# A change to a kernel

A Trainium2 kernel in Tile for eight cores. Each change is traced through the code before it is run; then its result is given, and at the end why.

## The inputs

From the reference program:

~~~python
D_MODEL = 1024
BATCH = 1
SEQ = 512
DEPTH = 1
D_MIX = D_MODEL
C_CONV = D_MIX // 2
C_POOL = D_MIX - C_CONV
CONV_HEADS = 8
CONV_WIDTH = 31
POOL_WINDOWS = (2, 4, 8, 16)
N_POOL_GROUPS = len(POOL_WINDOWS)
POOL_GROUP = C_POOL // N_POOL_GROUPS
D_IN = 2 * C_CONV + C_POOL
D_FF = ((8 * D_MODEL // 3 + 255) // 256) * 256
RMS_EPS = 1e-6
LN_EPS = 1e-5
DEPTH_2 = 2
CHUNK = 64
Q_BLOCK = 128
N_A_LAYERS = DEPTH_2 // 2
N_B_LAYERS = DEPTH_2 - N_A_LAYERS
HEAD_DIM = 64
FOX_HEADS = D_MODEL // HEAD_DIM
DIFF_HEADS = D_MODEL // (2 * HEAD_DIM)
DIFF_V_DIM = 2 * HEAD_DIM
D_FF_2 = 2816
CONV_WIDTH_2 = 3
ROPE_THETA = 10000.0
RMS_EPS_2 = 1e-5
DN_ALPHA = (2 * DEPTH_2) ** 0.25
DN_BETA = (8 * DEPTH_2) ** -0.25
_drawn_inputs = setup_float32
def setup_float32(seed=0):
    out = dict(first_inputs(seed))
    for name, value in second_inputs(seed + 1).items():
        if name != "x":
            out[name + "_2"] = value
    return out
def setup_float32(seed=0):
    import zlib
    import numpy as np
    out = dict(_drawn_inputs(seed))
    spreads = {}
    factors = {'b_in': 5.846, 'ln_b': 5.491, 'b_subln_g_2': 8.0, 'ffn_conv_b_2': 6.331}
    for name, (base, spread) in spreads.items():
        noise = np.random.default_rng([zlib.crc32(name.encode()), seed]).standard_normal(out[name].shape)
        drawn = base * np.exp(spread * noise) if base else spread * noise
        out[name] = __import__('jax').numpy.asarray(drawn.astype(out[name].dtype))
    for name, factor in factors.items():
        out[name] = (out[name] * factor).astype(out[name].dtype)
    return out
def setup_inputs():
    return {k: jnp.asarray(v).astype(jnp.bfloat16) for k, v in setup_float32(0).items()}
~~~

## The kernel

This version passes the check below. Parts that the changes do not touch are left out, as marked.

~~~python
import math
import ml_dtypes
import numpy as np
import concourse.bass as bass
from concourse import mybir
BF = mybir.dt.bfloat16
F32 = mybir.dt.float32
I32 = mybir.dt.int32
A = mybir.AluOpType
ACT = mybir.ActivationFunctionType
AX = mybir.AxisListType
GROUPS = [list(range(8))]
# ... lines 13 to 18 left out
def input_shard_spec():
    return {
        "w_gate": (None, None, ALL),
# ... lines 22 to 28 left out
def _const_pack():
    p = np.arange(128)
    ident = np.eye(128)
# ... lines 32 to 36 left out
    ones_c = np.full((128, 128), 1.0 / 512)
# ... lines 38 to 40 left out
    rep = np.tile(np.eye(64), (2, 1))
    first = np.concatenate([ident, ones_d, ones_c, rep], axis=1).astype(ml_dtypes.bfloat16)
# ... lines 43 to 56 left out
def kernel(tc, ins, outs):
    nc = tc.nc
    pid = nc.sync.partition_id()
# ... lines 60 to 68 left out
    with ExitStack() as es:
        wp = es.enter_context(tc.sbuf_pool(name="weights", bufs=1))
        ap = es.enter_context(tc.sbuf_pool(name="acts", bufs=1))
        sp = es.enter_context(tc.sbuf_pool(name="small", bufs=2))
        mixer = ExitStack()
        pm = es.enter_context(tc.psum_pool(name="pm", bufs=5))
        pt = es.enter_context(tc.psum_pool(name="pt", bufs=2))
        pst = es.enter_context(tc.psum_pool(name="pst", bufs=1))
        xp = mixer.enter_context(tc.sbuf_pool(name="mixer", bufs=1))
        ld = nc.sync.dma_start
        es.enter_context(tc.manual_schedule())
        x = ins["x"][0]
        ldp = nc.gpsimd.dma_start
        xin = xp.tile([128, 4, 1024], BF, name="xin")
        for t in range(2):
            ld(out=xin[:, t, :], in_=x[t * 128:(t + 1) * 128, :])
        warm = wp.tile([128, 1], F32, name="warm")
        nc.vector.memset(warm[:], 0.0)
        warm2 = wp.tile([128, 1], F32, name="warm2")
# ... lines 88 to 105 stand in the diff
        for two in range(2):
            ldp(out=rowa[0:15, two * 64:two * 64 + 64], in_=wd2[:, two, bass.ds(pidg * 64, 64)])
        ldp(out=rowa[15:16, 0:64], in_=wdw[30:31, bass.ds(pidg * 64, 64)])
        bi = ins["b_in"][0].rearrange("(s a p) -> a s p", s=3, a=8)
        for two in range(2):
            ldp(out=rowa[16:19, two * 64:two * 64 + 64], in_=bi[bass.ds(pidg, 1)].rearrange("o s p -> (o s) p"))
        ldp(out=rowa[19:20, 0:64], in_=ins["b_dw"][0].rearrange("(a p) -> a p", p=64)[bass.ds(pidg, 1)])
        sel = xp.tile([128, 8], F32, name="sel")
        ld(out=sel[:], in_=c_sel[bass.ds(pid * 128, 128), :])
        icnt = xp.tile([128, 512], F32, name="icnt")
        ld(out=icnt[64:128, :], in_=c_cnt[bass.ds(pid, 1), :].broadcast_to([64, 512]))
# ... lines 117 to 125 stand in the diff
        row_loads = []
        for name, src, n in [
            ("g_ffn", ins["g_ffn"][0], 8), ("g_final", ins["g_final"][:], 8),
            ("lag", ins["ln_attn_g_2"][:, :].rearrange("a b -> (a b)"), 16), ("lab", ins["ln_attn_b_2"][:, :].rearrange("a b -> (a b)"), 16),
            ("lfg", ins["ln_ffn_g_2"][:, :].rearrange("a b -> (a b)"), 16), ("lfb", ins["ln_ffn_b_2"][:, :].rearrange("a b -> (a b)"), 16),
            ("sub", ins["b_subln_g_2"][0], 1),
        ]:
            row_loads.append((nrow, n, src))
            ROW[name] = nrow
            nrow += n
        def load_rows():
            for r, n, src in row_loads:
                ldp(out=rows[r:r + n, :], in_=src.rearrange("(a p) -> a p", p=128))
        def gate(*tiles):
            for t in tiles:
                nc.gpsimd.memset(t, 0.0)
        def alloc_ffn(i, pl):
            return (pl.tile([128, 8, 352], BF, name=f"wg{i}"), pl.tile([128, 8, 352], BF, name=f"wu{i}"),
                    pl.tile([128, 3, 1024], BF, name=f"wd{i}"))
        def load_gu(w, src, half=None):
            gate(w[0:1, 0, 0:1])
            ld(out=w[:], in_=src)
        def load_down(wd, dsrc):
            gate(wd[0:1, 0, 0:1], wd[0:1, 2, 0:1])
            ld(out=wd[:, 0:2, :], in_=dsrc[0:256, :].rearrange("(k p) n -> p k n", p=128))
            ld(out=wd[0:96, 2, :], in_=dsrc[256:352, :])
        kp = lambda t: t.rearrange("(k p) n -> p k n", p=128)
        fwi = ins["ffn_w_in_2"]
        def gusrc(l, part):
            return kp(fwi[l])[:, :, bass.ds(pid * 352 + 2816 * part, 352)]
        ffn_w = [alloc_ffn(0, wp)]
        awi = kp(ins["a_w_in_2"][0])
# ... lines 158 to 165 left out
        wao = wp.tile([128, 1024], BF, name="wao")
        crow = wp.tile([16, 352], BF, name="crow")
        def load_fox():
            gate(wq[0:1, 0, 0:1])
            ld(out=wq[:], in_=awi[:, :, bass.ds(pid * 128, 128)])
            ld(out=wk[:], in_=awi[:, :, bass.ds(pid * 128 + 1024, 128)])
            ld(out=wv[:], in_=awi[:, :, bass.ds(pid * 128 + 2048, 128)])
            ld(out=wao[:], in_=ins["a_w_out_2"][0])
        def load_misc():
            ld(out=wf[:], in_=awi[:, :, bass.ds(pid * 2 + 3072, 2)])
            ld(out=bfx[0:64, :], in_=ins["a_b_f_2"][0:1, 1:2].broadcast_to([64, 1]))
            ld(out=bfx[64:128, :], in_=ins["a_b_f_2"][0:1, 0:1].broadcast_to([64, 1]))
            ld(out=cr[:], in_=c_rest[:, :].rearrange("p (a b) -> p a b", a=3))
            ld(out=cc_[:], in_=c_cols[:, :])
        def load_crow():
            for l in range(2):
                for part in range(2):
# ... lines 183 to 196 stand in the diff
            s[axis] = n
            return u.to_broadcast(s)
        def rs_seed(yi, xv):
            V.tensor_scalar(yi, xv.bitcast(I32), -0.5, RS_SEED, op0=A.mult, op1=A.add)
        def rs_steps(y, t, xv):
            return [
                lambda: V.tensor_tensor(t, y, y, A.mult),
                lambda: V.tensor_tensor(t, t, xv, A.mult),
                lambda: V.scalar_tensor_tensor(t, t, -RS_A, t, op0=A.add, op1=A.mult),
                lambda: V.scalar_tensor_tensor(y, t, RS_B, y, op0=A.add, op1=A.mult),
            ]
        def rsqrt(xv, n, parts=128, between=lambda: None):
            yi = sp.tile([128, n], I32, name="rs_y", tag=f"rs_y{n}")
            rs_seed(yi[:parts], xv)
            between()
            y = yi[:parts].bitcast(F32)
            t = sp.tile([128, n], F32, name="rs_t", tag=f"rs_t{n}")
            for f in rs_steps(y, t[:parts], xv):
                f()
                between()
            return y
        col = wp.tile([128, nrow], F32, name="col")
        cv = lambda name, n, off=0: col[:, ROW[name] + off:ROW[name] + off + n]
# ... lines 220 to 225 left out
        def scatter(src, h):
            dst = ap.tile([128, 256], BF, name=f"R{h}", tag=f"R{h}")
            with tc.collective(replica_groups=GROUPS, shared_outs=[dst[:]], shared_ins=[src], sems=1, stream=f"s{h}") as c:
                inc = c.remote_dma_broadcast_einops(dst[:], src, remote_sem=c.sems[0], reduce="R p S f -> S p f", op=A.add)
                c.wait_inc(c.sems[0], inc, acquire=[dst[:]], acquire_for_writing=[src])
            return dst
        def project(h, w, rhs, ksizes, hook=lambda: None):
            src = ap.tile([128, 8, 256], BF, name=f"src{h}", tag=f"src{h}")
            po = [pm.tile([128, 2, 256], F32, name="po", tag="mm") for _ in range(4)]
            last = len(ksizes) - 1
            for i, kn in enumerate(ksizes):
                if i == last:
                    hook()
                for dm in range(8):
                    nc.tensor.matmul(po[dm // 2][:, dm % 2, :], w(i, kn, dm), rhs(i, kn), start=(i == 0 and dm % 2 == 0), stop=(i == last and dm % 2 == 1))
            for d2 in range(4):
                o = src[:, :, d2 * 64:(d2 + 1) * 64].rearrange("p s (j t) -> p s j t", j=2)
                i_ = po[d2][:].rearrange("p j (s t) -> p s j t", s=8)
                if d2 % 2 == 0:
                    nc.scalar.copy(o, i_)
                else:
                    V.tensor_copy(o, i_)
            return scatter(src[:], h)
        ccol = wp.tile([128, 3, 16], F32, name="ccol")
        def pre_conv():
            crp = pt.tile([128, 3, 16], BF, name="crp", tag="pt")
            nc.gpsimd.memset(ccol[:], 0.0)
            for m, (o, n) in enumerate(FM):
                nc.tensor.transpose(crp[:n, m, :], crow[:, o:o + n], ident[0:16, 0:16])
            nc.scalar.copy(ccol[:, 0:2, :], crp[:, 0:2, :])
            nc.scalar.copy(ccol[0:96, 2, :], crp[0:96, 2, :])
        f2 = lambda t: t.rearrange("p a b -> p (a b)")
        act1 = nc.scalar.activation
        xT = xp.tile([128, 8, 512], BF, name="xT")
        CU = xp.tile([128, 544], BF, name="CU")
        PU = xp.tile([128, 544], BF, name="PU")
        nc.gpsimd.memset(CU[:, 0:30], 0.0)
# ... lines 263 to 272 stand in the diff
            cap = pt.tile([128, 8], BF, name="cag", tag="pt")
# ... lines 274 to 318 stand in the diff
            if i == 1:
                ZP[h] = (pm.tile([128, 2, 256], F32, name="zag", tag="mm"), pm.tile([128, 256], F32, name="zpp", tag="mm"))
# ... lines 321 to 357 stand in the diff
        res = [wp.tile([128, 8, 32], F32, name=f"res{h}") for h in range(2)]
        G = [None, None]
        def finish(h, R, ln, g, b, done):
# ... lines 361 to 367 stand in the diff
            var = sp.tile([128, 32], F32, name="var", tag="var32")
            yi = sp.tile([128, 32], I32, name="rs_y", tag="rs_y32")
            t = sp.tile([128, 32], F32, name="rs_t", tag="rs_t32")
            y = yi[:].bitcast(F32)
            r = res[h]
            keep = R is None
            P = nc.gpsimd
            def add():
                if keep:
                    pass
                elif ln:
                    V.scalar_tensor_tensor(f2(r[:]), f2(r[:]), ALPHA, R[:], op0=A.mult, op1=A.add)
                else:
                    V.tensor_tensor(r[:], r[:], R[:].rearrange("p (c t) -> p c t", c=8), A.add)
                nc.scalar.activation(st[:, :, 0, :], r[:], ACT.Square)
                if ln:
                    V.tensor_copy(st[:, :, 1, :], r[:])
# ... lines 385 to 403 stand in the diff
                rs_seed(yi[:], var[:])
            def result():
                yb = ap.tile([128, 8, 32], BF, name=f"yb{h}", tag=f"yb{h}")
                if ln:
                    V.tensor_tensor(d[:], d[:], bc(y, 8, 1), A.mult)
                    V.tensor_tensor(yb[:], d[:], bc(b, 32), A.add)
                else:
                    V.tensor_tensor(yb[:], d[:], bc(y, 8, 1), A.mult)
                done(h, yb)
                if done is not to_gather:
                    pass
                elif ln:
                    P.tensor_tensor(r[:], d[:], bc(b, 32), A.add)
                elif not keep:
                    P.tensor_tensor(r[:], d[:], bc(y, 8, 1), A.mult)
            return [add, stats, center] + ([square, var1, var2] if ln else []) + [guess] + rs_steps(y, t[:], var[:]) + [result]
# ... lines 420 to 535 stand in the diff
        ffn_w.append(alloc_ffn(1, lp))
        ffn_w.append(alloc_ffn(2, lp))
        bq = kp(ins["b_w_q_2"][0])
        kvw = kp(ins["kv_w_2"][:, :])
        wq2 = lp.tile([128, 8, 2, 64], BF, name="wq2")
        wk2 = lp.tile([128, 8, 2, 64], BF, name="wk2")
        wv2 = lp.tile([128, 8, 128], BF, name="wv2")
        trig = lp.tile([128, 2, 512], F32, name="trig")
        lamt = lp.tile([128, 256], BF, name="lamt")
        wbo = lp.tile([128, 1024], BF, name="wbo")
        def load_diff():
            gate(wk2[0:1, 0, 0, 0:1], wv2[0:1, 0, 0:1], wq2[0:1, 0, 0, 0:1])
            for i in range(2):
                ld(out=wk2[:, :, i, :], in_=kvw[:, :, bass.ds(pid * 64 + 512 * i, 64)])
            ld(out=wv2[:], in_=kvw[:, :, bass.ds(pid * 128 + 1024, 128)])
            for i in range(2):
                ld(out=wq2[:, :, i, :], in_=bq[:, :, bass.ds(pid * 64 + 512 * i, 64)])
        def load_diff2():
            gate(trig[0:1, 0, 0:1], wbo[0:1, 0:1])
            ld(out=trig[:], in_=c_trig[:, :, :])
            ld(out=lamt[:], in_=ins["b_lambda_2"][:, :, :].rearrange("a b c -> a (b c)").broadcast_to([128, 256]))
            ld(out=wbo[:], in_=ins["b_w_out_2"][0])
        def emit(h, yb):
            tp = pt.tile([128, 2, 128], BF, name="fin", tag="pt")
            for q in range(4):
                for j in range(2):
                    nc.tensor.transpose(tp[32 * q:32 * q + 32, j, :], yb[:, 2 * q + j, :], ident, tile_position=(0, 32 * q))
            fo = ap.tile([128, 256], BF, name=f"fo{h}", tag=f"fo{h}")
            V.tensor_copy(fo[:], tp[:].rearrange("p a b -> p (a b)"))
            og = gather(fo[:], h, "o")
            for q in range(4):
                dst = outs[0][0][h * 256:(h + 1) * 256, q * 256:(q + 1) * 256].rearrange("(r t) d -> t r d", t=32)
                ld(out=dst, in_=og[32 * q:32 * q + 32, :, :])
# ... lines 569 to 571 left out
        def hook(n=1):
            for _ in range(n):
                if pending:
                    pending.pop(0)()
        def drain():
            while pending:
                hook()
        def ffn(i, h, conv=None):
            wg, wu, wd = ffn_w[i]
            Gh = G[h]
            hm = ap.tile([128, 3, 256], BF, name=f"hm{h}", tag=f"hm{h}")
            def up(m):
                o, n = FM[m]
                pg = pm.tile([128, 2, 256], F32, name="pg", tag="mm")
                for j, w in enumerate((wg, wu)):
# ... lines 587 to 589 left out
                if conv is not None:
                    nc.scalar.copy(conv[0][:n, m, :, 2 + 256 * h:258 + 256 * h], pg[:n])
                return pg
            def conv3(m, pg):
# ... lines 594 to 597 left out
                cg = pm.tile([128, 2, 256], F32, name="cg", tag="mm")
# ... lines 599 to 602 left out
            def silu(m, cg):
                n = FM[m][1]
                s = sp.tile([128, 256], BF, name="sg", tag="sg", bufs=3)
                if conv is None:
                    nc.scalar.activation(s[:n], cg[:n, 0, :], ACT.Silu)
                else:
                    nc.scalar.activation(s[:n], cg[:n, 0, :], ACT.Silu, bias=ccol[:n, m, conv[1] * 8 + 3:conv[1] * 8 + 4])
                return s
            def mul(m, cg, s):
                n = FM[m][1]
                if conv is None:
                    V.tensor_tensor(hm[:n, m, :], s[:n], cg[:n, 1, :], A.mult)
                else:
                    c = conv[1] * 8 + 7
                    V.scalar_tensor_tensor(hm[:n, m, :], cg[:n, 1, :], ccol[:n, m, c:c + 1], s[:n], op0=A.add, op1=A.mult)
# ... lines 618 to 620 left out
            c0 = conv3(0, p0)
            s0 = silu(0, c0)
# ... lines 623 to 625 left out
            mul(0, c0, s0)
            c1 = conv3(1, p1)
            s1 = silu(1, c1)
            hook(4)
            mul(1, c1, s1)
# ... lines 631 to 633 left out
            mul(2, c2, s2)
            return project(h, lambda i_, kn, dm: wd[:kn, i_, dm * 128:(dm + 1) * 128], lambda i_, kn: hm[:kn, i_, :], [n for _, n in FM], drain)
# ... lines 636 to 641 left out
        def pre_fox():
# ... lines 643 to 646 left out
            nc.scalar.copy(QA[0][64:128, :], selc[64:128].to_broadcast([64, 512]))
            nc.scalar.copy(QA[1][0:64, :], selc[0:64].to_broadcast([64, 512]))
            nc.scalar.copy(wfx[:, :, 0:64], wf[:, :, 1:2].to_broadcast([128, 8, 64]))
            nc.scalar.copy(wfx[:, :, 64:128], wf[:, :, 0:1].to_broadcast([128, 8, 64]))
# ... lines 651 to 653 left out
        def proj(w, Gh, tag="mm"):
            p = pm.tile([128, 256], F32, name="pj", tag=tag)
# ... lines 656 to 658 left out
        def vtrans(vt, dst, h):
            tp = pt.tile([128, 256], BF, name="vtp", tag="pt")
            for tt in range(2):
                nc.tensor.transpose(tp[:, tt * 128:(tt + 1) * 128], vt[:, tt * 128:(tt + 1) * 128], ident)
            nc.scalar.copy(dst(slice(2 * h, 2 * h + 2)), tp[:].rearrange("p (a b) -> p a b", a=2))
        def out_t(O, OT, eng):
            tp = pt.tile([128, 2, 128], BF, name="otp", tag="pt")
            for a in range(2):
                nc.tensor.transpose(tp[:, a, :], O[:, a, :], ident)
            eng(OT[:], tp[:].rearrange("p a b -> p (a b)"))
        def scores(lhsT, rhs, mask, qt):
            n = (qt + 1) * 128
            S = pm.tile([128, 512], F32, name="S", tag="mm")
            if n > 128:
                nc.tensor.matmul(S[:, 0:n - 128], lhsT, rhs(slice(0, n - 128)), start=True, stop=True)
            nc.tensor.matmul(S[:, n - 128:n], lhsT, rhs(slice(n - 128, n)), start=True, stop=False)
            nc.tensor.matmul(S[:, n - 128:n], ident, mask, start=False, stop=True)
# ... lines 676 to 682 left out
        def attend(h, Q, K, mask, pv, post, mid, early):
            units = [(qt, i) for qt in (2 * h, 2 * h + 1) for i in range(2)]
            S, ST, Dn, PT = {}, {}, {}, {}
            def s(u):
                qt, i = units[u]
                S[u] = scores(Q(i, slice(qt * 128, (qt + 1) * 128)), lambda c: K(i, c), mask, qt)
            def kq(u):
                qt, i = units[u]
                ST[u] = pm.tile([128, 512], F32, name="ST", tag="mm")
                for kt in range(qt + 1):
                    nc.tensor.matmul(ST[u][:, kt * 128:(kt + 1) * 128], K(i, slice(kt * 128, (kt + 1) * 128)),
                                     Q(i, slice(qt * 128, (qt + 1) * 128)), start=(kt == 0), stop=False)
                nc.tensor.matmul(ST[u][:, qt * 128:(qt + 1) * 128], mask, ident, start=False, stop=False)
            def mx(u):
                Dn[u] = sp.tile([128, 128], BF, name="Dn", bufs=4)
                V.tensor_scalar(Dn[u][:], ident, rowmax(S[u], units[u][0])[:], None, op0=A.mult)
            def fin(u):
                n = (units[u][0] + 1) * 128
                nc.tensor.matmul(ST[u][:, 0:n].rearrange("p (a b) -> p a b", b=128), ones1[:], bc(Dn[u][:], n // 128, 1), start=False, stop=True)
# ... lines 702 to 708 left out
            mx(0)
            mid()
            mx(1)
# ... lines 712 to 716 left out
            mx(2)
# ... lines 718 to 721 left out
            mx(3)
# ... lines 723 to 735 left out
        def fox(h):
            Gh = G[h]
            hs = slice(h * 256, (h + 1) * 256)
            pf = proj(lambda k: wfx[:, k, :], Gh)
            spl = sp.tile([128, 256], F32, name="spl")
            nc.scalar.activation(spl[:], pf[:], ACT.Softplus, scale=-1.0, bias=bff[:])
            table(ACT.Exp)
            pq = proj(lambda k: wq[:, k, :], Gh)
            V.tensor_tensor_scan(Cc[:, hs], ones512[:, 0:256], spl[:], 0.0 if h == 0 else Cc[:, 255:256], op0=A.mult, op1=A.subtract)
            for i in range(2):
                r = slice(i * 64, i * 64 + 64)
                o = slice(64 - i * 64, 128 - i * 64)
                nc.scalar.mul(QA[i][r, hs], pq[r, :], 0.125)
                V.tensor_copy(KA[i][o, hs], Cc[o, hs])
                lo = slice(96 - i * 64, 97 - i * 64)
                V.tensor_tensor(KA[i][lo, hs], Cc[lo, hs], KA[i][lo, hs], A.subtract)
            pk = proj(lambda k: wk[:, k, :], Gh)
            for i in range(2):
                r = slice(i * 64, i * 64 + 64)
                nc.scalar.copy(KA[i][r, hs], pk[r, :])
# ... lines 756 to 758 left out
            def values():
                pv = proj(lambda k: wv[:, k, :], Gh)
                vt = sp.tile([128, 256], BF, name="vt")
                nc.scalar.copy(vt[:], pv[:])
                tp = pt.tile([128, 2, 2, 64], BF, name="vtp", tag="pt")
                for tt in range(2):
                    nc.tensor.transpose(tp[:, tt].rearrange("p a b -> p (a b)"), vt[:, tt * 128:(tt + 1) * 128], ident)
                nc.scalar.copy(Vt[:, 2 * h:2 * h + 2, :, 0:64], tp[:])
            def pv_(u, unit, PT):
                qt, i = unit
                if u == 0:
                    po[0] = pm.tile([128, 4, 65], F32, name="pO", tag="mm")
                for kt in range(qt + 1):
                    nc.tensor.matmul(po[0][:, u, :], PT[:, kt * 128:(kt + 1) * 128], Vt[:, kt, i, 0:65], start=(kt == 0), stop=(kt == qt))
            def post(a):
# ... lines 774 to 776 left out
                V.tensor_tensor(O[:, a], p[:, :, 0:64], bc(rl[:], 64), A.mult)
            attend(h, lambda i, c: QA[i][:, c], lambda i, c: KA[i][:, c], causal, pv_, post, values, False)
            table(ACT.Silu if h else ACT.Softplus)
            drain()
            out_t(O[:].rearrange("p a b c -> p a (b c)"), OT, nc.scalar.copy)
            return project(h, lambda i_, kn, dm: wao[:, dm * 128:(dm + 1) * 128], lambda i_, kn: OT[:], [128])
        U = lp.tile([128, 3, 2, 514], BF, name="U")
        Dg = [lp.tile([128, 3, 8, 128], BF, name=f"Dg{l}") for l in range(2)]
        def diag(l):
            for m in range(3):
                for j in range(2):
                    for q in range(3):
                        c = l * 8 + j * 4 + q
                        V.tensor_scalar(Dg[l][:, m, j * 4 + q, :], ident, ccol[:, m, c:c + 1], None, op0=A.mult)
# ... lines 791 to 794 left out
        def pre_diff():
# ... lines 796 to 800 left out
            V.tensor_reduce(ls[:], lt[:], axis=AX.X, op=A.add)
            nc.scalar.activation(ls[:], ls[:], ACT.Exp)
            V.scalar_tensor_tensor(nlam[:], ls[:, 1:2], -LAM0, ls[:, 0:1], op0=A.add, op1=A.subtract)
            V.tensor_single_scalar(subg[:], cv("sub", 1), 1.0 - LAM0, op=A.mult)
        Vb = lp.tile([128, 4, 130], BF, name="Vb")
        def rope(p, h, scale, o, eng):
            hs = slice(h * 256, (h + 1) * 256)
            raw = sp.tile([128, 256], BF, name="raw")
            nc.scalar.mul(raw[:], p[:], scale)
            t1 = sp.tile([128, 256], F32, name="t1")
            V.scalar_tensor_tensor(t1[:], p[:], scale, trig[:, 0, hs], op0=A.mult, op1=A.mult)
            def second():
                ps = pm.tile([128, 256], F32, name="psw", tag="mm")
                nc.tensor.matmul(ps[:], perm, raw[:], start=True, stop=True)
                t2 = sp.tile([128, 256], F32, name="t2")
                V.tensor_tensor(t2[:], ps[:], trig[:, 1, hs], A.mult)
                eng.tensor_tensor(o[:, hs], t1[:], t2[:], A.add)
            return second
        def diff(h):
# ... lines 820 to 828 left out
            nc.scalar.copy(vt[:], pv[:])
            OT = ap.tile([128, 256], BF, name=f"OT{h}", tag=f"OT{h}")
            ss = sp.tile([128, 2], F32, name="oss")
# ... lines 832 to 834 left out
            def pv_(u, unit, PT):
                qt, i = unit
                a = u // 2
                if i == 0:
                    po[0] = pm.tile([128, 2, 130], F32, name="pO2", tag="mm")
# ... lines 840 to 843 left out
            def post(a):
# ... lines 845 to 851 left out
                nc.scalar.mul(t[:], p[:, 1, 0:128], r2[:, 1:2])
                V.tensor_tensor(O[:, a, :], t[:], p[:, 0, 0:128], A.add)
                sq = sp.tile([128, 128], F32, name="osq")
                nc.scalar.activation(sq[:], O[:, a, :], ACT.Square, accum_out=ss[:, a:a + 1])
# ... lines 856 to 861 left out
            tp = pt.tile([128, 2, 128], F32, name="otp", tag="pt")
# ... lines 863 to 886 left out
        for i, (compute, fin) in enumerate(stages):
            for h in range(2):
                R = compute(h)
# ... lines 890 to 894 left out
~~~

## The check

Each version is built for the chip and then run in the instruction-level simulator with its race detector on. The run must end, and the outputs must be finite and agree with the reference within bounds. A version can fail by a data race, a semaphore race, a deadlock, NaN or inf, wrong values, a read of memory that it has not written, or a refusal by the build. The simulator fills memory that was never written with NaN and refuses most reads of bytes that still belong to an earlier tile. Tile gives a tile its slot at its first write; tiles of one tag take their slots in the order in which the code first writes them, while other ready work may be reordered; a deadlock over slots is found when the kernel is built. The race detector takes semaphore waits and drains, with what follows from them, as order. Queue order serves between TensorE's matmuls and transposes, except in the row-tile case below; on another engine it does not order a compute instruction's write after an earlier compute instruction's read, whatever the distance. It also counts as data races, when nothing orders them, two engines on one PSUM bank and 32-partition quadrant, reads included; two matmuls from different row tiles of one tiling mode into one bank and quadrant; and two Pool instructions in which different Q7 cores both read or both write the same 16 partitions, the cores being counted from each operand's start partition. A wait on an engine's compute instruction covers its earlier compute instructions. Most reads of SBUF or PSUM bytes last written under another tensor's name are refused, padding included.

## Change 1, to the kernel above

~~~diff
--- before.py
+++ after.py
@@ -88,18 +88,22 @@
         def table(f):
             nc.scalar.activation(warm2[:], warm[:], f)
         table(ACT.Silu)
+        zero = xp.tile([128, 256], BF, name="zero")
+        nc.gpsimd.memset(zero[:], 0.0)
         cf = wp.tile([128, 448], BF, name="cf")
         nc.scalar.dma_start(out=cf[:], in_=c_first[:, :])
         ident, ones_d, ones_c, rep = cf[:, 0:128], cf[:, 128:256], cf[0:64, 256:320], cf[:, 384:448]
-        w_in = xp.tile([128, 8, 3, 64], BF, name="w_in")
-        for i in range(3):
-            ld(out=w_in[:, :, i, :], in_=ins["w_in"][0].rearrange("(k p) n -> p k n", p=128)[:, :, bass.ds(pid * 64 + 512 * i, 64)])
+        w_in = [xp.tile([128, 8, 2, 64], BF, name=f"w_in{i}") for i in range(3)]
+        for i in (1, 0, 2):
+            ld(out=w_in[i][:, :, 0, :], in_=ins["w_in"][0].rearrange("(k p) n -> p k n", p=128)[:, :, bass.ds(pid * 64 + 512 * i, 64)])
         for t in range(2, 4):
             ld(out=xin[:, t, :], in_=x[t * 128:(t + 1) * 128, :])
         rowg = xp.tile([8, 128], BF, name="rowg")
-        rowa = xp.tile([40, 128], BF, name="rowa")
+        rowa = xp.tile([20, 128], BF, name="rowa")
+        rowb = xp.tile([20, 128], BF, name="rowb")
         V = nc.vector
         V.memset(rowa[:], 0.0)
+        V.memset(rowb[:], 0.0)
         ldp(out=rowg[:], in_=ins["g_mix"][0].rearrange("(a p) -> a p", p=128))
         wdw = ins["w_dw"][0]
         wd2 = wdw[0:30, :].rearrange("(j two) c -> j two c", two=2)
@@ -117,9 +121,9 @@
         xo = xp.tile([64, 1024], BF, name="xo")
         for h in range(2):
             ld(out=xo[h * 32:h * 32 + 32, :], in_=x[bass.ds(pid * 32 + h * 256, 32), :])
-        for r, name in ((20, "ln_g"), (28, "ln_b")):
-            nc.gpsimd.dma_start(out=rowa[r:r + 8, 0:64], in_=ins[name][0].rearrange("(a p) -> a p", p=64))
-        nc.gpsimd.dma_start(out=rowa[36:40, :], in_=ins["s_pool"][0].rearrange("(a p) -> a p", p=128))
+        for r, name in ((0, "ln_g"), (8, "ln_b")):
+            nc.gpsimd.dma_start(out=rowb[r:r + 8, 0:64], in_=ins[name][0].rearrange("(a p) -> a p", p=64))
+        nc.gpsimd.dma_start(out=rowb[16:20, :], in_=ins["s_pool"][0].rearrange("(a p) -> a p", p=128))
         rows = wp.tile([128, 128], BF, name="rows")
         ROW = {}
         nrow = 0
@@ -183,14 +187,14 @@
                     r = l * 8 + part * 4
                     ld(out=crow[r:r + 3, :], in_=ins["ffn_conv_w_2"][l][:, bass.ds(pid * 352 + part * 2816, 352)])
                     ld(out=crow[r + 3:r + 4, :], in_=ins["ffn_conv_b_2"][l:l + 1, bass.ds(pid * 352 + part * 2816, 352)])
+        wo_c = xp.tile([128, 4, 1024], BF, name="wo_c")
+        w_pool = xp.tile([128, 8, 128], BF, name="w_pool")
+        wo_p = xp.tile([128, 4, 1024], BF, name="wo_p")
+        ld(out=w_pool[64:128], in_=ins["w_pool"][0].rearrange("g a b -> (g a) b").rearrange("(r q) b -> q r b", q=64))
+        ld(out=wo_p[:], in_=ins["w_out"][0][512:1024, :].rearrange("(k p) n -> p k n", p=128))
+        ld(out=wo_c[:], in_=ins["w_out"][0][0:512, :].rearrange("(k p) n -> p k n", p=128))
         load_misc()
         load_crow()
-        wo_c = xp.tile([64, 8, 1024], BF, name="wo_c")
-        ld(out=wo_c[:], in_=ins["w_out"][0][0:512, :].rearrange("(r q) n -> q r n", q=64))
-        w_pool = xp.tile([128, 8, 128], BF, name="w_pool")
-        ld(out=w_pool[64:128], in_=ins["w_pool"][0].rearrange("g a b -> (g a) b").rearrange("(r q) b -> q r b", q=64))
-        wo_p = xp.tile([128, 4, 1024], BF, name="wo_p")
-        ld(out=wo_p[:], in_=ins["w_out"][0][512:1024, :].rearrange("(k p) n -> p k n", p=128))
         def bc(t, n, axis=2):
             u = t.unsqueeze(axis)
             s = list(u.shape)
@@ -263,10 +267,10 @@
         nc.gpsimd.memset(PU[:, 0:17], 0.0)
         M = [xp.tile([128, 8, 32], BF, name=f"M{h}") for h in range(2)]
         ca = xp.tile([128, 8], F32, name="ca")
-        cb = xp.tile([128, 40], F32, name="cb")
+        cb = xp.tile([128, 20], F32, name="cb")
+        cb2 = xp.tile([128, 20], F32, name="cb2")
         hb = xp.tile([128, 1], F32, name="hb")
         tap = xp.tile([128, 16], F32, name="tap")
-        Wz = xp.tile([128, 8, 3, 2, 64], BF, name="Wz")
         Dc = xp.tile([128, 16, 64], BF, name="Dc")
         Dp = xp.tile([128, 8, 64], BF, name="Dp")
         def prep_g():
@@ -274,45 +278,44 @@
             nc.tensor.transpose(cap[:], rowg[:], ident[0:8, 0:8])
             V.tensor_copy(ca[:, 0:8], cap[:])
         def prep_cols():
-            cap = pt.tile([128, 40], BF, name="cap", tag="pt")
-            nc.tensor.transpose(cap[:], rowa[:], ident[0:40, 0:40])
+            cap = pst.tile([128, 20], BF, name="cap", tag="st")
+            nc.tensor.transpose(cap[:], rowa[:], ident[0:20, 0:20])
             V.tensor_copy(cb[:], cap[:])
             V.tensor_single_scalar(hb[:], cb[:, 17:18], 0.5, op=A.mult)
             V.tensor_single_scalar(tap[:], cb[:, 0:16], 0.5, op=A.mult)
-        def scale_win(k):
-            o = Wz[:, k]
-            i_ = w_in[:, k].unsqueeze(2).to_broadcast([128, 3, 2, 64])
-            if k < 5:
-                V.tensor_scalar(o, i_, ca[:, k:k + 1], None, op0=A.mult)
-            else:
-                nc.scalar.mul(o, i_, ca[:, k:k + 1])
-        onesf = xp.tile([128, 128], F32, name="onesf")
-        nc.gpsimd.memset(onesf[:], 1.0)
-        Rb = xp.tile([128, 512], F32, name="Rb")
-        ssx = [xp.tile([128, 2], F32, name=f"xss{h}") for h in range(2)]
+        def prep_cols2():
+            cap = pst.tile([128, 20], BF, name="cap2", tag="st")
+            nc.tensor.transpose(cap[:], rowb[:], ident[0:20, 0:20])
+            nc.scalar.copy(cb2[:], cap[:])
+        def warm_up(n):
+            wps = pm.tile([128, 256], F32, name="wps", tag="mm")
+            for _ in range(n):
+                nc.tensor.matmul(wps[:], zero[:, 0:128], zero[:], start=True, stop=True)
+        ssx = xp.tile([128, 4], F32, name="xss")
+        ss_ = [xp.tile([128, 1], F32, name=f"xss{t}") for t in range(4)]
+        dr_ = [xp.tile([128, 128], BF, name=f"xdr{t}") for t in range(4)]
         def sq_x(t):
             sq = xp.tile([128, 1024], BF, name="xsq", tag="xsq")
-            act1(sq[:], xin[:, t, :], ACT.Square, accum_out=ssx[t // 2][:, t % 2:t % 2 + 1])
-        def tr_x(t):
-            tp = pt.tile([128, 8, 128], BF, name="xtp", tag="pt")
-            for k in range(8):
-                nc.tensor.transpose(tp[:, k, :], xin[:, t, k * 128:(k + 1) * 128], ident)
-            for q in range(2):
-                V.tensor_copy(xT[:, 4 * q:4 * q + 4, t * 128:(t + 1) * 128], tp[:, 4 * q:4 * q + 4, :])
-        def row_scale(h, between=lambda: None):
-            ss = ssx[h]
+            act1(sq[:], xin[:, t, :], ACT.Square, accum_out=ss_[t][:])
+        def row_scale(t, between=lambda: None):
+            ss = ss_[t]
             V.tensor_scalar(ss[:], ss[:], 1.0 / 1024, 1e-6, op0=A.mult, op1=A.add)
             between()
-            return rsqrt(ss[:], 2, between=between)
-        dg = [xp.tile([128, 2, 128], F32, name=f"dg{h}") for h in range(2)]
-        def row_diag(h, r):
-            for i in range(2):
-                V.tensor_scalar(dg[h][:, i, :], ident, r[:, i:i + 1], None, op0=A.mult)
-        def row_bcast(h):
-            rp = pst.tile([128, 256], F32, name="rp", tag="st")
-            for i in range(2):
-                nc.tensor.matmul(rp[:, i * 128:(i + 1) * 128], onesf[:], dg[h][:, i, :], start=True, stop=True)
-            V.tensor_copy(Rb[:, h * 256:(h + 1) * 256], rp[:])
+            r = rsqrt(ss[:], 1, between=between)
+            V.tensor_scalar(dr_[t][:], ident, r[:], None, op0=A.mult)
+        def tr_x(t):
+            tps = []
+            for q in range(2):
+                tp = pt.tile([128, 4, 128], F32, name="xtp", tag="pt")
+                for k in range(4):
+                    nc.tensor.matmul(tp[:, k, :], xin[:, t, (4 * q + k) * 128:(4 * q + k + 1) * 128], dr_[t][:], start=(k == 0), stop=(k == 3))
+                tps.append(tp)
+            return tps
+        def ev_x(t, tps):
+            ts = slice(t * 128, (t + 1) * 128)
+            for k in range(4):
+                nc.scalar.mul(xT[:, 4 + k, ts], tps[1][:, k, :], ca[:, 4 + k:5 + k])
+            V.tensor_tensor(xT[:, 0:4, ts], tps[0][:], bc(ca[:, 0:4], 128), A.mult)
         ZP = {}
         def zmat(h, i):
             hs = slice(h * 256, (h + 1) * 256)
@@ -321,37 +324,36 @@
             zp, zq = ZP[h]
             o = zp[:, i, :] if i < 2 else zq[:]
             for k in range(8):
-                nc.tensor.matmul(o, Wz[:, k, i].rearrange("p a b -> p (a b)"), xT[:, k, hs], start=(k == 0), stop=(k == 7))
+                nc.tensor.matmul(o, w_in[i][:, k].rearrange("p a b -> p (a b)"), xT[:, k, hs], start=(k == 0), stop=(k == 7))
         def gates(h):
-            hs = slice(h * 256, (h + 1) * 256)
             zp, zq = ZP[h]
-            zs = xp.tile([128, 3, 256], F32, name="zs", tag="zs")
-            R_ = Rb[:, hs]
-            V.tensor_tensor(zs[:, 1, :], zp[:, 1, :], R_, A.mult)
-            act1(zs[:, 1, :], zs[:, 1, :], ACT.Tanh, scale=0.5, bias=hb[:])
-            V.tensor_tensor(zs[:, 0, :], zp[:, 0, :], R_, A.mult)
-            nc.scalar.activation(zs[:, 0, :], zs[:, 0, :], ACT.Identity, bias=cb[:, 16:17])
-            V.tensor_tensor(zs[:, 2, :], zq[:], R_, A.mult)
+            zs = xp.tile([128, 2, 256], F32, name="zs", tag="zs")
+            act1(zs[:, 1, :], zp[:, 1, :], ACT.Tanh, scale=0.5, bias=hb[:])
+            act1(zs[:, 0, :], zp[:, 0, :], ACT.Identity, bias=cb[:, 16:17])
             c = h * 256
-            act1(PU[0:64, c + 16:c + 272], zs[0:64, 2, :], ACT.Identity, bias=cb[0:64, 18:19])
-            act1(PU[64:128, c + 17:c + 273], zs[64:128, 2, :], ACT.Identity, bias=cb[64:128, 18:19])
+            act1(PU[0:64, c + 16:c + 272], zq[0:64, :], ACT.Identity, bias=cb[0:64, 18:19])
             V.scalar_tensor_tensor(CU[0:64, c + 30:c + 286], zs[0:64, 1, :], 1.0, zs[0:64, 0, :], op0=A.add, op1=A.mult)
             V.scalar_tensor_tensor(CU[64:128, c + 29:c + 285], zs[64:128, 1, :], 1.0, zs[64:128, 0, :], op0=A.add, op1=A.mult)
+            V.tensor_scalar(PU[64:128, c + 17:c + 273], zq[64:128, :], cb[64:128, 18:19], None, op0=A.add)
+        VP = {}
         def convs(h):
-            hs = slice(h * 256, (h + 1) * 256)
             c = h * 256
-            vp = pm.tile([128, 2, 256], F32, name="vp", tag="mm")
+            vp = VP[h] = pm.tile([128, 2, 256], F32, name="vp", tag="mm")
+            for j in range(15):
+                nc.tensor.matmul(vp[0:64, 0, :], Dc[:, j, :], CU[:, c + 2 * j:c + 2 * j + 256], start=(j == 0), stop=False)
+            nc.tensor.matmul(vp[0:64, 0, :], Dc[0:64, 15, :], CU[0:64, c + 30:c + 286], start=False, stop=True)
             for j in range(8):
                 nc.tensor.matmul(vp[64:128, 1, :], Dp[:, j, :], PU[:, c + 16 - 2 * j:c + 272 - 2 * j], start=(j == 0), stop=(j == 7),
                                  tile_position=(0, 64))
-            for j in range(15):
-                nc.tensor.matmul(vp[0:64, 0, :], Dc[:, j, :], CU[:, c + 2 * j:c + 2 * j + 256], start=(j == 0), stop=False)
-            nc.tensor.matmul(vp[0:64, 0, :], Dc[0:64, 15, :], CU[0:64, c + 30:c + 286], start=False, stop=True)
+        def conv_send(h):
+            c = h * 256
+            hs = slice(h * 256, (h + 1) * 256)
+            vp = VP[h]
             mx = xp.tile([128, 8, 32], BF, name=f"mx{h}")
             yp = xp.tile([128, 256], F32, name="yp", tag="yp")
+            act1(f2(mx[0:64]), vp[0:64, 0, :], ACT.Identity, bias=cb[0:64, 19:20])
             V.tensor_tensor(yp[64:128], vp[64:128, 1, :], icnt[64:128, hs], A.mult)
             V.tensor_tensor(f2(mx[64:128]), yp[64:128], PU[64:128, c + 17:c + 273], A.subtract)
-            act1(f2(mx[0:64]), vp[0:64, 0, :], ACT.Identity, bias=cb[0:64, 19:20])
             with tc.collective(replica_groups=GROUPS, shared_outs=[M[h][:]], sems=1, stream=f"s{h}") as c_:
                 inc = c_.remote_dma_broadcast_einops(M[h][:], mx[:], remote_sem=c_.sems[0], rearrange="R p S f -> S p R f")
                 c_.wait_inc(c_.sems[0], inc, acquire=[M[h][:]])
@@ -361,7 +363,7 @@
             eps = 1e-5 if ln else 1e-6
             k = 2 if ln else 1
             st = sp.tile([128, 8, 2, 32], BF, name="st", tag="st8_32")
-            ps = pst.tile([128, 2, 32], F32, name="stp", tag="st")
+            T = {}
             d = sp.tile([128, 8, 32], F32, name="nd", tag="nd8_32")
             m = sp.tile([128, 32], F32, name="mn", tag="mn32")
             m2 = sp.tile([128, 32], F32, name="m2", tag="m232")
@@ -385,19 +387,20 @@
                 else:
                     P.tensor_tensor(d[:], r[:], bc(g, 32), A.mult)
             def stats():
+                ps = T["ps"] = pst.tile([128, 2, 32], F32, name="stp", tag="st")
                 for c in range(8):
                     nc.tensor.matmul(ps[:, 0:k, :], ones_d, st[:, c, 0:k, :], start=(c == 0), stop=(c == 7))
             def center():
                 if ln:
-                    V.tensor_copy(m[:], ps[:, 1, :])
+                    V.tensor_copy(m[:], T["ps"][:, 1, :])
                     P.tensor_tensor(d[:], r[:], bc(m[:], 8, 1), A.subtract)
                     P.tensor_tensor(d[:], d[:], bc(g, 32), A.mult)
                 else:
-                    V.tensor_single_scalar(var[:], ps[:, 0, :], eps, op=A.add)
+                    V.tensor_single_scalar(var[:], T["ps"][:, 0, :], eps, op=A.add)
             def square():
                 V.tensor_tensor(m2[:], m[:], m[:], A.mult)
             def var1():
-                V.scalar_tensor_tensor(var[:], ps[:, 0, :], eps, m2[:], op0=A.add, op1=A.subtract)
+                V.scalar_tensor_tensor(var[:], T["ps"][:, 0, :], eps, m2[:], op0=A.add, op1=A.subtract)
             def var2():
                 V.tensor_single_scalar(var[:], var[:], eps, op=A.max)
             def guess():
@@ -420,116 +423,117 @@
         def to_gather(h, yb):
             G[h] = gather(f2(yb[:]), h, "g")
         def mixout(h):
-            pp = pm.tile([128, 4, 32], F32, name="pp", tag="mm")
             Mc = M[h][0:64]
-            sq = xp.tile([64, 8, 32], BF, name=f"msq{h}")
-            act1(sq[:], Mc, ACT.Square)
-            ps = pst.tile([64, 2, 32], F32, name="mst", tag="st")
-            for i, t in enumerate((Mc, sq[:])):
+            tile = lambda n, sh, dt=F32: xp.tile(sh, dt, name=f"{n}{h}")
+            sq, m, m2, var = tile("msq", [64, 8, 32], BF), tile("mm_", [64, 32]), tile("mm2", [64, 32]), tile("mvar", [64, 32])
+            d, yi, t = tile("md", [64, 8, 32]), tile("mry", [64, 32], I32), tile("mrt", [64, 32])
+            yq, yc = tile("yq", [128, 4, 32], BF), tile("yc", [128, 4, 32], BF)
+            y = yi[:].bitcast(F32)
+            T = {}
+            def a():
+                act1(sq[:], Mc, ACT.Square)
+                ps = T["ps"] = pt.tile([64, 2, 32], F32, name="mst", tag="pt")
+                pp = T["pp"] = pm.tile([128, 4, 32], F32, name="pp", tag="mm")
                 for r in range(8):
-                    nc.tensor.matmul(ps[:, i, :], ones_c, t[:, r, :], start=(r == 0), stop=(r == 7))
-            for g in range(4):
-                for i in range(2):
-                    nc.tensor.matmul(pp[:, g, :], w_pool[64:128, 2 * g + i, :], M[h][64:128, 2 * g + i, :], start=(i == 0), stop=(i == 1))
-            m = xp.tile([64, 32], F32, name=f"mm_{h}")
-            V.tensor_copy(m[:], ps[:, 0, :])
-            yield
-            m2 = xp.tile([64, 32], F32, name=f"mm2{h}")
-            V.tensor_tensor(m2[:], m[:], m[:], A.mult)
-            d = xp.tile([64, 8, 32], F32, name=f"md{h}")
-            nc.gpsimd.tensor_tensor(d[:], Mc, bc(m[:], 8, 1), A.subtract)
-            nc.gpsimd.tensor_tensor(d[:], d[:], bc(cb[0:64, 20:28], 32), A.mult)
-            yield
-            var = xp.tile([64, 32], F32, name=f"mvar{h}")
-            V.scalar_tensor_tensor(var[:], ps[:, 1, :], 1e-5, m2[:], op0=A.add, op1=A.subtract)
-            yield
-            V.tensor_single_scalar(var[:], var[:], 1e-5, op=A.max)
-            yield
-            yi = xp.tile([64, 32], I32, name=f"mry{h}")
-            y = yi[:].bitcast(F32)
-            t = xp.tile([64, 32], F32, name=f"mrt{h}")
-            rs_seed(yi[:], var[:])
-            yield
-            yq = xp.tile([128, 4, 32], BF, name=f"yq{h}")
-            V.tensor_tensor(yq[:], pp[:], bc(cb[:, 36:40], 32), A.mult)
-            yield
-            for f in rs_steps(y, t[:], var[:]):
-                f()
-                yield
-            hp = pm.tile([128, 8, 32], F32, name="hp", tag="mm")
-            for k in range(4):
-                for dm in range(8):
-                    nc.tensor.matmul(hp[:, dm, :], wo_p[:, k, dm * 128:(dm + 1) * 128], yq[:, k, :], start=(k == 0 and dm == 0), stop=False)
-            V.tensor_tensor(d[:], d[:], bc(y, 8, 1), A.mult)
-            yield
-            V.tensor_tensor(d[:], d[:], bc(cb[0:64, 28:36], 32), A.add)
-            yc = xp.tile([64, 8, 32], BF, name=f"yc{h}")
-            act1(yc[:], d[:], ACT.Silu)
-            yield
-            for dm in range(8):
+                    nc.tensor.matmul(ps[:, 0, :], ones_c, Mc[:, r, :], start=(r == 0), stop=(r == 7))
+                for g in range(4):
+                    for i in range(2):
+                        nc.tensor.matmul(pp[:, g, :], w_pool[64:128, 2 * g + i, :], M[h][64:128, 2 * g + i, :], start=(i == 0), stop=(i == 1))
                 for r in range(8):
-                    nc.tensor.matmul(hp[:, dm, :], wo_c[:, r, dm * 128:(dm + 1) * 128], yc[:, r, :], start=False, stop=(r == 7 and dm == 7))
-            V.tensor_tensor(res[h][:], hp[:], resx[:, :, h * 32:(h + 1) * 32], A.add)
-            yield
-            for step in finish(h, None, False, cv("g_ffn", 8), None, to_gather)[0:]:
-                step()
-                yield
+                    nc.tensor.matmul(ps[:, 1, :], ones_c, sq[:, r, :], start=(r == 0), stop=(r == 7))
+            def c():
+                V.tensor_tensor(m2[:], m[:], m[:], A.mult)
+                nc.gpsimd.tensor_tensor(d[:], Mc, bc(m[:], 8, 1), A.subtract)
+                nc.gpsimd.tensor_tensor(d[:], d[:], bc(cb2[0:64, 0:8], 32), A.mult)
+            def i():
+                hp = T["hp"] = pm.tile([128, 8, 32], F32, name="hp", tag="mm")
+                for k in range(4):
+                    for dm in range(8):
+                        nc.tensor.matmul(hp[:, dm, :], wo_p[:, k, dm * 128:(dm + 1) * 128], yq[:, k, :], start=(k == 0 and dm == 0), stop=False)
+                V.tensor_tensor(d[:], d[:], bc(y, 8, 1), A.mult)
+            def j():
+                V.tensor_tensor(d[:], d[:], bc(cb2[0:64, 8:16], 32), A.add)
+                dv = d[:].rearrange("p (a b) t -> p a b t", b=2)
+                for b in range(2):
+                    act1(yc[b * 64:b * 64 + 64], dv[:, :, b, :], ACT.Silu)
+            def k():
+                for kk in range(4):
+                    for dm in range(8):
+                        nc.tensor.matmul(T["hp"][:, dm, :], wo_c[:, kk, dm * 128:(dm + 1) * 128], yc[:, kk, :], start=False, stop=(kk == 3 and dm == 7))
+            return [
+                a,
+                lambda: V.tensor_copy(m[:], T["ps"][:, 0, :]),
+                c,
+                lambda: V.scalar_tensor_tensor(var[:], T["ps"][:, 1, :], 1e-5, m2[:], op0=A.add, op1=A.subtract),
+                lambda: V.tensor_single_scalar(var[:], var[:], 1e-5, op=A.max),
+                lambda: rs_seed(yi[:], var[:]),
+                lambda: V.tensor_tensor(yq[:], T["pp"][:], bc(cb2[:, 16:20], 32), A.mult),
+            ] + rs_steps(y, t[:], var[:]) + [
+                i, j, k,
+                lambda: V.tensor_tensor(res[h][:], T["hp"][:], resx[:, :, h * 32:(h + 1) * 32], A.add),
+            ] + finish(h, None, False, cv("g_ffn", 8), None, to_gather)
+        warm_up(22)
         sq_x(0)
-        tr_x(0)
         sq_x(1)
-        tr_x(1)
         prep_g()
-        for k in (0, 5, 1, 6, 2, 7, 3, 4):
-            scale_win(k)
-        r0 = row_scale(0)
+        row_scale(0)
+        tp0 = tr_x(0)
+        row_scale(1)
+        ev_x(0, tp0)
+        sq_x(2)
+        tp1 = tr_x(1)
+        ev_x(1, tp1)
+        V.tensor_copy(w_in[1][:, :, 1, :], w_in[1][:, :, 0, :])
+        nc.gpsimd.tensor_copy(w_in[2][:, :, 1, :], w_in[2][:, :, 0, :])
+        nc.scalar.copy(w_in[0][:, :, 1, :], w_in[0][:, :, 0, :])
+        sq_x(3)
+        row_scale(2)
         zmat(0, 1)
-        tr_x(2)
-        sq_x(2)
+        zmat(0, 0)
         prep_cols()
-        zmat(0, 0)
-        todo = [lambda j=j: V.tensor_tensor(Dc[:, 4 * j:4 * j + 4, :], bc(rep, 4, 1), bc(tap[:, 4 * j:4 * j + 4], 64), A.mult) for j in range(4)]
+        zmat(0, 2)
+        tp2 = tr_x(2)
+        gates(0)
+        row_scale(3)
+        ev_x(2, tp2)
+        for j in range(4):
+            V.tensor_tensor(Dc[:, 4 * j:4 * j + 4, :], bc(rep, 4, 1), bc(tap[:, 4 * j:4 * j + 4], 64), A.mult)
         nc.gpsimd.tensor_tensor(Dp[:], bc(rep, 8, 1), bc(sel[:], 64), A.mult)
         load_rows()
-        def some():
-            if todo:
-                todo.pop(0)()
-        row_diag(0, r0)
-        tr_x(3)
-        sq_x(3)
-        r1 = row_scale(1, some)
-        row_bcast(0)
-        zmat(0, 2)
-        gates(0)
-        row_diag(1, r1)
+        tp3 = tr_x(3)
+        ev_x(3, tp3)
+        convs(0)
+        conv_send(0)
+        load_gu(ffn_w[0][0], kp(ins["w_gate"][0]))
         for i in (1, 0, 2):
             zmat(1, i)
-        row_bcast(1)
+        gates(1)
         xop = pt.tile([128, 8, 64], BF, name="xop", tag="pt")
         for k in range(8):
             nc.tensor.transpose(xop[:, k, :], xo[:, k * 128:(k + 1) * 128], ident[0:64, 0:64])
-        gates(1)
-        convs(0)
-        load_gu(ffn_w[0][0], kp(ins["w_gate"][0]))
+        prep_cols2()
+        resx = xp.tile([128, 8, 64], BF, name="resx")
+        nc.scalar.copy(resx[:], xop[:])
         convs(1)
+        c0, c1 = mixout(0), mixout(1)
+        def run(c, n):
+            for _ in range(n):
+                c.pop(0)()
+        run(c0, 1)
+        conv_send(1)
         load_gu(ffn_w[0][1], kp(ins["w_up"][0]))
         load_down(ffn_w[0][2], ins["w_down"][0])
-        resx = xp.tile([128, 8, 64], BF, name="resx")
-        chains = [mixout(0), mixout(1)]
-        def adv(c_, n=1):
-            for _ in range(n):
-                next(chains[c_], None)
-        adv(0)
         colp = pt.tile([128, 128], BF, name="colp", tag="pt")
         nc.tensor.transpose(colp[:, 0:nrow], rows[0:nrow, :], ident[0:nrow, 0:nrow])
         nc.scalar.copy(col[:], colp[:, 0:nrow])
-        nc.scalar.copy(resx[:], xop[:])
         pre_conv()
-        adv(0, 5)
-        for _ in range(6):
-            adv(0)
-            adv(1)
-        adv(0, 12)
-        adv(1, 30)
+        run(c0, 13)
+        run(c1, 1)
+        run(c0, 2)
+        while c0:
+            run(c1, 1)
+            run(c0, 1)
+        run(c1, len(c1))
         load_fox()
         mixer.close()
         lp = es.enter_context(tc.sbuf_pool(name="late", bufs=1))
~~~

### Trace

1. The diff in order.
- `zero` [128,256] bf16 is added in `xp`. `w_in` becomes three tiles [128,8,2,64] with only half 0 loaded. `rowa` shrinks to 20 rows and `rowb` [20,128] takes the `ln_g`, `ln_b` and `s_pool` rows.
- `wo_c` becomes [128,4,1024]. It, `w_pool` and `wo_p` load before `load_misc()`.
- `cb` is cut to 20 columns and `cb2` is added; `Wz` is removed. `cap` moves from tag "pt" to pst tag "st", as does the new `cap2`.
- `onesf`, `Rb`, `dg` and `scale_win` go. `ss_`, `dr_`, `warm_up`, a matmul-based `tr_x` and `ev_x` arrive.
- `gates` reads PSUM directly. `convs` splits into `convs` and `conv_send`.
- `finish` creates `stp` inside `stats`. `mixout` becomes a list of steps, with `mst` in "pt" and `yc` [128,4,32]. The main sequence is reordered.

2. Row packing. `V.memset(rowb[:], 0.0)` covers all 20 rows. DMAs then fill rows 0-7, 8-15 (64 columns each) and 16-19. Old columns 20:28, 28:36 and 36:40 become `cb2` 0:8, 8:16 and 16:20, and the readers use exactly those. `rowa` keeps rows 0-19, so `cb[:, 16:20]` and `tap` keep their meaning. The transposes use `ident[0:20, 0:20]`, write bf16 from bf16, and 20 is even, so every pair fills an aligned PSUM word.

3. Is each half of `w_in` written before `zmat` reads it? Half 0 comes from the three DMAs, `i in (1, 0, 2)`. Half 1 comes from V for tile 1, gpsimd for tile 2 and scalar for tile 0, all written ahead of `zmat(0, 1)`. All are SBUF to SBUF, so Pool is legal. `w_in[i][:, k]` flattens to 128 columns, the 64 channels twice, as `Wz` held.

4. The scaled transpose. For k=0..3, `matmul(tp[:, k, :], xin[...], dr_[t][:], start=(k == 0), stop=(k == 3))` gives x.T @ diag(r), that is [feature, token] scaled by the row factor. `tp` is 4*128*4 = 2048 bytes, one bank. Could k=1 add onto old data? The start at k=0 clears the bits of the whole bank on all four quadrants; the later matmuls hit other columns with clear bits and overwrite (the Trainium skill, PSUM page). `ev_x` scales chunk 4+k by `ca[:, 4 + k:5 + k]` on ScalarE and chunks 0-3 with `bc(ca[:, 0:4], 128)` on VectorE, from two different banks. `nc.scalar.mul` with a column and a PSUM input is legal.

5. Numerical effect: r is rounded to bf16 in `dr_`, about 0.2% per token. Formerly `w_in*g` and `xT` were bf16 and r was fp32. One rounding of comparable size moves and one is added, which is unlikely to break the bounds. `gates` drops the multiply by `R_` because `xT` already carries r; tanh gets 0.5*z + 0.5*b as before.

6. Order of producers. `sq_x(0)` and `sq_x(1)` precede `row_scale(0)` and `row_scale(1)`; `sq_x(2)` and `sq_x(3)` precede `row_scale(2)` and `row_scale(3)`. Each `row_scale(t)` precedes `tr_x(t)`, and `prep_g` precedes the first `ev_x`. `zmat(0, ...)` reads token columns 0:256, written by `ev_x(0)` and `ev_x(1)`. `prep_cols` precedes `gates(0)`, so `hb` and `cb` exist. `zmat(1, ...)` follows `ev_x(3)`.

7. Tag "pt", two slots: cag, two xtp per t for t=0..3, xop, mst0, colp, crp, mst1. `tr_x(1)` follows `ev_x(0)` and `tr_x(2)` follows `ev_x(1)`, so both slots have a reader written first. `tr_x(3)` follows `ev_x(2)`. Then xop is copied to `resx` before `run(c0, 1)` writes mst0. While mst0 lives, colp takes the other slot, and its copy to `col` precedes crp.

8. Could crp block if it had to wait for mst0 instead? mst0's readers are the copy to `m` and the `var` step on VectorE. They need only PE work of `a` already queued and `m2` on VectorE, nothing behind crp. No cycle either way.

9. Tag "st", one slot: cap, cap2, stp0, stp1. Steps per chain: 7 + 4 + 3 + 1 + 9 = 24. `run(c0, 1)`, `run(c0, 13)` and `run(c0, 2)` consume 16, ending at `add`. The while loop runs 8 times: first c1's `m` copy with c0's `stats`, then c1's `c` with c0's `center`, lastly c1 step 9 with c0's `result`. c1's `stats` is step 17, long after `center` has read stp0. The last `run(c1, len(c1))` executes 15 steps. No slot wait is circular.

10. Tag "mm", five slots: wps, zag0, zpp0, vp0, zag1, zpp1, vp1, pp0, hp0, pp1, hp1. wps has no reader; its last access is TensorE's own full-row-tile matmul, so a following full-K tile is ordered by the queue. The others have their readers written before five more tiles are needed.

11. Banks in `convs`. Dc writes `vp[0:64, 0, :]` and Dp writes `vp[64:128, 1, :]`: disjoint quadrants, so Dp's start does not clear Dc's bits. Swapping the two series is harmless. In `conv_send`, ScalarE reads quadrants 0-1 and VectorE quadrants 2-3. In `gates`, `zq` is split the same way.

12. Does `convs(0)` before `gates(1)` read unwritten columns? CU[0:64] is read to column 285 and written 30..285; CU[64:128] is read to 283 and written 29..284; columns 0:30 are zeroed. PU is read from 2 to 271, which the memset of 0:17 and `gates(0)` cover.

13. `mixout`. `ps[:, 0]` finishes before `ps[:, 1]` starts and clears the bank; no later matmul adds to `ps[:, 0]`. The w_pool matmuls use rows 64:128 but write pp, another bank. `yc[b*64+q, a]` takes `d[q, 2a+b]`, channel a*128 + b*64 + q, which is row p of block k=a in the new `wo_c`. Both halves are written before `k()` reads them.

14. Is the write from partitions 0:64 into 64:128 in `act1(yc[...], dv[:, :, b, :], ACT.Silu)` legal? Each operand has its own start address, and the Trainium skill's VectorE model judges input and output start quadrants separately; starts of 0 and 64 with 64 channels fit. The SBUF page forbids later dims stepping partitions, and dims here are partition, a, t.

15. Cross-core order. `run(c0, 1)` puts Square of M[0] on ScalarE ahead of `conv_send(1)`. It waits for peers' first sends, and every core issues `conv_send(0)` earlier without needing the second exchange. No cycle. Streams s0 and s1 stay separate.

16. Space and names. The mixer pool shrinks: Wz (6144), half of wo_c (8192), Rb, dg and onesf outweigh w_in's extra 3072, zero, rowb and dr_. `ssx` is created and never written, hence never takes a slot. Nothing printed still uses `Wz`, `Rb`, `adv` or `chains`.

17. Pool pairs. The `zero` memset, the w_in copy, Dp and the `d` operations all start at partition 0, so cores map identically.

18. Weighing: no fault was met. The riskiest new access is the partition-shifted `yc` write with the re-laid `wo_c`, closed by `"p (a b) t -> p a b t", b=2` matching `"(k p) n -> p k n"`. Next is the one-slot "st" tag, closed by the step count. The residual doubt is the bf16 row factor and lines not shown. The forecast is a pass.

Verdict before the run: it passes the check (chance of passing: 86 in 100).

### Result

The version passed the check.

## Why change 1 passed

A near version deadlocked:

~~~text
concourse.bass_interp.DeadlockException: Deadlock detected!
Tile stp_523 (needed by I-712, InstMatmult from kernel.py::391) is waiting for a slot of tag 'st' of pool 'pst' (bufs=1); all of that tag's slots are held by mst_682.
If the tiles on a line above must be live at the same time, raise bufs= for their tag or give some of them another tag.
Core 0, ins I-713, InstMatmult from kernel.py::391 deadlocked waiting for instruction I-712, InstMatmult from kernel.py::391 to start in instruction I-713
Core 0, ins I-714, InstMatmult from kernel.py::391 deadlocked waiting for instruction I-713, InstMatmult from kernel.py::391 to start in instruction I-714
[cut]
~~~

From that version to this one:

~~~diff
--- before.py
+++ after.py
@@ -364,5 +364,5 @@
             k = 2 if ln else 1
             st = sp.tile([128, 8, 2, 32], BF, name="st", tag="st8_32")
-            ps = pst.tile([128, 2, 32], F32, name="stp", tag="st")
+            T = {}
             d = sp.tile([128, 8, 32], F32, name="nd", tag="nd8_32")
             m = sp.tile([128, 32], F32, name="mn", tag="mn32")
@@ -388,17 +388,18 @@
                     P.tensor_tensor(d[:], r[:], bc(g, 32), A.mult)
             def stats():
+                ps = T["ps"] = pst.tile([128, 2, 32], F32, name="stp", tag="st")
                 for c in range(8):
                     nc.tensor.matmul(ps[:, 0:k, :], ones_d, st[:, c, 0:k, :], start=(c == 0), stop=(c == 7))
             def center():
                 if ln:
-                    V.tensor_copy(m[:], ps[:, 1, :])
+                    V.tensor_copy(m[:], T["ps"][:, 1, :])
                     P.tensor_tensor(d[:], r[:], bc(m[:], 8, 1), A.subtract)
                     P.tensor_tensor(d[:], d[:], bc(g, 32), A.mult)
                 else:
-                    V.tensor_single_scalar(var[:], ps[:, 0, :], eps, op=A.add)
+                    V.tensor_single_scalar(var[:], T["ps"][:, 0, :], eps, op=A.add)
             def square():
                 V.tensor_tensor(m2[:], m[:], m[:], A.mult)
             def var1():
-                V.scalar_tensor_tensor(var[:], ps[:, 0, :], eps, m2[:], op0=A.add, op1=A.subtract)
+                V.scalar_tensor_tensor(var[:], T["ps"][:, 0, :], eps, m2[:], op0=A.add, op1=A.subtract)
             def var2():
                 V.tensor_single_scalar(var[:], var[:], eps, op=A.max)
@@ -432,5 +433,5 @@
             def a():
                 act1(sq[:], Mc, ACT.Square)
-                ps = T["ps"] = pst.tile([64, 2, 32], F32, name="mst", tag="st")
+                ps = T["ps"] = pt.tile([64, 2, 32], F32, name="mst", tag="pt")
                 pp = T["pp"] = pm.tile([128, 4, 32], F32, name="pp", tag="mm")
                 for r in range(8):
~~~

The easiest place to break was the one-slot tag "st" of `pst`. The settled order rule decides it: a slot is given at the first write, in the code's write order, and a build-time deadlock follows when a first write waits for a slot whose holder's last reader in turn waits on that write.

In the near version `mst` also used "st". `run(c1, 1)` first writes the second chain's `mst` after `run(c0, 13)`, and `stats` of the first chain is its step 17, in the first trip of `while c0`. So `stp` waits for that `mst`, as the message says: `stp_523` is waiting and "all of that tag's slots are held by mst_682". The id alone does not name the chain, but the order does: the second chain's `mst` is the last tile of this tag first written before that `stats`.

That `mst` is still needed by `V.scalar_tensor_tensor(var[:], T["ps"][:, 1, :], ...)`, step 4 of c1, reached in the third trip. The first chain's `center` on VectorE stands in the second trip and needs `stats`. The cycle closes.

Now `T["ps"] = pt.tile([64, 2, 32], F32, name="mst", tag="pt")` takes `mst` out of "st", leaving `cap`, `cap2` and two `stp` there up to the end of both chains. The first `stp` is read by `center` in trip two, before c1's `stats`. Moving the `stp` creation into `stats` likely did not matter alone, since a tile() call takes no slot; that split is not run.

The trace in hindsight. Steps 7 to 9 decided it: they place `mst` in "pt", and count 24 steps per chain, 16 run before the loop, 8 trips and 15 left for c1; all recount correctly. The trace cleared the "st" tag without saying what an `mst` there would do, and step 8 tested only the first chain's `mst` against `crp`. Step 14 rested on a VectorE model for a ScalarE write from partitions 0:64 into 64:128. The run settles, in the build and the simulator only, that this write and the bf16 row factor of step 5 are accepted. Nothing about the chip is settled by it.

To carry over. When two step lists are interleaved over a PSUM tag with one slot, write out the first writes of that tag in issue order and check that each tile's last reader comes before the next first write and before any same-engine instruction that waits on it.
